# A change to a kernel

A Trainium2 kernel in raw Bass. Each change is traced through the code before it is run; then its result is given, and at the end why.

## The inputs

From the reference program:

~~~python
D_MODEL = 1024
BATCH = 1
SEQ = 1024
DEPTH = 1
DEC_BATCH = 8
DEC_SEQ = 8
PAST_LEN = 4096
PAGE_SIZE = 128
POOL_WIDTH = D_MODEL // 2
POOL_WINDOWS = (2, 4, 8, 16)
N_POOL_GROUPS = len(POOL_WINDOWS)
POOL_GROUP = POOL_WIDTH // N_POOL_GROUPS
POOL_STATE = max(POOL_WINDOWS) - 1
HEAD_DIM = 64
N_HEADS = (D_MODEL // 2) // HEAD_DIM
N_KV_HEADS = 2
GQA_GROUP = N_HEADS // N_KV_HEADS
WINDOW = 128
BLOCK = WINDOW
KV_BUF = min(WINDOW, PAST_LEN)
ATTN_WIDTH = N_HEADS * HEAD_DIM
KV_WIDTH = N_KV_HEADS * HEAD_DIM
ATTN_SCALE = HEAD_DIM ** -0.5
N_BRANCHES = 2
IN_WIDTH = POOL_WIDTH + ATTN_WIDTH + 2 * KV_WIDTH + N_BRANCHES * D_MODEL
SPLITS = (POOL_WIDTH, POOL_WIDTH + ATTN_WIDTH, POOL_WIDTH + ATTN_WIDTH + KV_WIDTH,
          POOL_WIDTH + ATTN_WIDTH + 2 * KV_WIDTH)
D_FF = 2816
CONV_WIDTH = 3
CONV_STATE = CONV_WIDTH - 1
EPS = 1e-6
kernel_name = "hybrid_pool_swa_sink_convffn_step"
_drawn_inputs = setup_inputs
def setup_inputs(seed: int = 0) -> dict:
    key = jax.random.key(seed)
    ks = jax.random.split(key, 20)
    def nrm(k, shape, scale):
        return jax.random.normal(k, shape, jnp.float32) * scale
    return {
        "x_prompt": nrm(ks[0], (BATCH, SEQ, D_MODEL), 1.0),
        "x_sample": nrm(ks[1], (DEC_BATCH, DEC_SEQ, D_MODEL), 1.0),
        "state_pool": nrm(ks[2], (DEPTH, DEC_BATCH, POOL_STATE, POOL_WIDTH), 1.0),
        "cache_k": nrm(ks[3], (DEPTH, DEC_BATCH, KV_BUF, N_KV_HEADS, HEAD_DIM), 1.0),
        "cache_v": nrm(ks[4], (DEPTH, DEC_BATCH, KV_BUF, N_KV_HEADS, HEAD_DIM), 1.0),
        "state_conv": nrm(ks[5], (DEPTH, DEC_BATCH, CONV_STATE, 2 * D_FF), 1.0),
        "g_mix": 1.0 + nrm(ks[6], (DEPTH, D_MODEL), 0.02),
        "w_in": nrm(ks[7], (DEPTH, D_MODEL, IN_WIDTH), D_MODEL ** -0.5),
        "w_pool_grp": nrm(ks[8], (DEPTH, N_POOL_GROUPS, POOL_GROUP, POOL_GROUP), POOL_GROUP ** -0.5),
        "pool_scale": 1.0 + nrm(ks[9], (DEPTH, POOL_WIDTH), 0.02),
        "sinks": nrm(ks[10], (DEPTH, N_HEADS), 0.5),
        "w_branch_pool": nrm(ks[11], (DEPTH, POOL_WIDTH, D_MODEL), POOL_WIDTH ** -0.5),
        "w_branch_attn": nrm(ks[12], (DEPTH, ATTN_WIDTH, D_MODEL), ATTN_WIDTH ** -0.5),
        "w_out": nrm(ks[13], (DEPTH, D_MODEL, D_MODEL), D_MODEL ** -0.5),
        "g_ffn": 1.0 + nrm(ks[14], (DEPTH, D_MODEL), 0.02),
        "w_up": nrm(ks[15], (DEPTH, D_MODEL, 2 * D_FF), D_MODEL ** -0.5),
        "conv_w": nrm(ks[16], (DEPTH, CONV_WIDTH, 2 * D_FF), CONV_WIDTH ** -0.5),
        "conv_b": nrm(ks[17], (DEPTH, 2 * D_FF), 0.01),
        "w_down": nrm(ks[18], (DEPTH, D_FF, D_MODEL), D_FF ** -0.5),
        "g_final": 1.0 + nrm(ks[19], (D_MODEL,), 0.02),
    }
def setup_inputs(seed=0):
    import zlib
    import numpy as np
    out = dict(_drawn_inputs(seed))
    spreads = {}
    factors = {'g_mix': 2.736,
     'pool_scale': 6.08,
     'sinks': 56.119,
     'g_ffn': 7.938,
     'conv_b': 21.942,
     'g_final': 8.091}
    for name, (base, spread) in spreads.items():
        noise = np.random.default_rng([zlib.crc32(name.encode()), seed]).standard_normal(out[name].shape)
        drawn = base * np.exp(spread * noise) if base else spread * noise
        out[name] = __import__('jax').numpy.asarray(drawn.astype(out[name].dtype))
    for name, factor in factors.items():
        out[name] = (out[name] * factor).astype(out[name].dtype)
    return out
~~~

## The kernel

This version passes the check below. Parts that the changes do not touch are left out, as marked.

~~~python
from contextlib import ExitStack
import concourse.bass as bass
from concourse import mybir
F32 = mybir.dt.float32
F32R = mybir.dt.float32r
ALU = mybir.AluOpType
ACT = mybir.ActivationFunctionType
AX = mybir.AxisListType
P = 128
D = 1024
SEQ = 1024
DEC_B, DEC_T = 8, 8
# ... lines 13 to 17 left out
PADS = slice(T, TP)
POOL_W = D // 2
NG = 4
PSTATE = 15
UEXT = PSTATE + SEQ + DEC_B * (PSTATE + DEC_T)
USAMP = PSTATE + SEQ
HD = 64
NQ = 4
WIN = 128
NBLK = SEQ // WIN
SCALE = HD ** -0.5
MASKED = -1e30
SKEYS = WIN + DEC_T
D_FF = 2816
NFF = D_FF // P
CSTATE = 2
SPACED = DEC_B * (CSTATE + DEC_T)
EXT_P = SPACED + CSTATE
EXT_S = EXT_P + SEQ
EXT = EXT_S + NSAMP
NCONV = EXT_S - CSTATE
NROW = CSTATE + CSTATE * DEC_B
EPS = 1e-6
NTILE = 9
TILE_ROWS = [P] * (SEQ // P) + [NSAMP]
X_PAIR = [(6, 7), (4, 5), (1, 2), (6, 7), (4, 5), (1, 2), (6, 7), (2, 5), (6, 7)]
X_FREED = {3: 1, 4: 2, 5: 3, 6: 4, 7: 6, 8: 7}
FILL_PIECES = [(0, 2 * P, 0, 0), (2 * P, 2 * P, 0, 2 * P), (4 * P, 2 * P, 1, 0), (6 * P, 2 * P + NSAMP, 2, 0)]
N_U, N_Q = 4, 4
CHUNK_V, CHUNK_K, CHUNK_GATE = 8, 9, 10
CHUNK_BRANCH = CHUNK_GATE + 16
CHUNK_OUT = CHUNK_BRANCH + KD
CHUNK_UP = CHUNK_OUT + KD
N_CHUNKS = CHUNK_UP + 2 * NFF
ENTRIES = ([("u", g) for g in range(4)] + [("q", 0), ("q", 1), ("pool", 0), ("q", 2), ("pool", 1), ("q", 3),
           ("v", 0), ("pool", 2), ("k", 0), ("pool", 3)])
FIRST_CHUNK = {"u": 0, "q": N_U, "v": CHUNK_V, "k": CHUNK_K}
FILL_GATE = len(ENTRIES)
FILL_BRANCH = FILL_GATE + 16
FILL_OUT = FILL_BRANCH + 2 * KD
# ... lines 58 to 63 stand in the diff
    return {0: 10, 1: 16}[s] if isinstance(s, int) and s < 2 else s * 2 + 17
AUX_SAMPLE = [(9, 11, 12, 13), (15, 17, 18, 19)]
AUX_X = 2 * 15 + 18
AUX_SSQ = AUX_X
AUX_RMS = AUX_SSQ + 1
HALF = 272
KH = KD // 2
NHALF = 2 * NFF
PRODUCT_OF = {"a11": "p1", "a12": "p2", "s4": "p3", "a22": "p4", "s1": "p5", "s2": "p6", "s3": "p7"}
SLOTS = list(PRODUCT_OF)
def slot_count(x, j):
    if j == 0:
        return ("a11", "s1", "a12", "s2", "s3", "a22", "s4").index(x) + 1
    return 7 * j + ("a11", "s2", "s1", "a12", "s3", "a22", "s4").index(x) + 1
def sum_count(x, j):
    if j == 0:
        return {"s1": 1, "s2": 2, "s3": 3, "s4": 4}[x]
    return 4 * j + {"s1": 1, "s2": 2, "s4": 3, "s3": 4}[x]
T4_FIRST, T4_LAST = 1, 2
T3_LOW = 2
THIRDS = [(0, NP), (NP, NP), (2 * NP, T - 2 * NP)]
GATE_CUTS = [(0, 416), (416, 416), (832, T - 832)]
SEG = 3 * P
PASSES = [(0, 1, 2), (3, 4, NTILE - 1), (5, 6, 7)]
ORDER = [j for tiles in PASSES for j in tiles]
PASS_AT = [(0, SEG), (SEG, 2 * P), (5 * P, SEG)]
PAIR = [(6, 7), (0, 2), (4, 5), (1, 3)]
DH = D // 2
# ... lines 92 to 102 left out
class Chain:
    def __init__(self, eng, sem):
        self.eng, self.sem, self.n = eng, sem, 0
    def link(self, ins):
        ins.then_inc(self.sem, 1)
        self.n = self.n + 1
        self.eng.wait_ge(self.sem, self.n)
# ... lines 110 to 113 left out
def hybrid_layer(nc, x_prompt, x_sample, state_pool, cache_k, cache_v, state_conv, g_mix, w_in, w_pool_grp,
# ... lines 115 to 126 left out
    wba_v = w_branch_attn[0].rearrange("(v c d) n -> v d c n", v=2, c=NQ)
# ... lines 128 to 135 left out
    with ExitStack() as ctx:
# ... lines 137 to 150 left out
                t = nc.alloc_sbuf_tensor_at(name, [P] + shape[1:], dt, offset=self.at)
                self.at += (n + 31) // 32 * 32
                assert self.at <= self.end, (name, self.at - self.end)
                return t
        ROW = TP * 4
        REG_H = region(16 * ROW)
        REG_M = region(16 * ROW)
        REG_UP = region(16384)
        REG_RAW = region(8192)
        REG_DN = region(24576)
        REG_MISC = region(22944)
        at = Place(REG_UP, 16384)
        up_hi = at("up_hi", [P, 2, KD, P], F32R)
        up_lo = at("up_lo", [P, 2, KD, P], F32R)
        raw = Place(REG_RAW, 8192)("raw", [P, 2, KD, P])
        at = Place(REG_MISC, 22944)
        ident = at("ident", [P, P])
        ssq = at("ssq", [P, NTILE])
        root = at("root", [P, NTILE])
        rstd = at("rstd", [P, NTILE])
        ssq2 = at("ssq2", [P, 3, NTILE])
        asamp = at("asamp", [P, NSAMP])
        gfin_b = Place(at.at, 4096)("gfin_b", [P, D])
        ones = at("ones", [P, P])
        cols = at("cols", [P, 4 * 2 * NFF + KD + NG])
        cw = cols[:, 0:8 * NFF].rearrange("p (a c) -> p a c", a=4)
        gffn = cols[:, 8 * NFF:8 * NFF + KD]
        pscale = cols[:, 8 * NFF + KD:8 * NFF + KD + NG]
# ... lines 179 to 185 stand in the diff
        sink_s = at("sink_s", [P, 2])
        sink_t = at("sink_t", [P, 2])
        smx = at("smx", [P, 4])
        snegm = at("snegm", [P, 4])
        ssum = at("ssum", [P, 4])
        sesink = at("sesink", [P, 4])
        sden = at("sden", [P, 4])
        srec = at("srec", [P, 4])
        wgrp = at("wgrp", [P, NG, P])
        vnew = at("vnew", [P, DEC_B, P])
        qblk_at = at.at
        qblk = at("qblk", [P, NQ, WIN])
        upack = at("upack", [P, NG, NSAMP])
        qpack = at("qpack", [P, DEC_B, NQ, DEC_T])
        sprob = at("sprob", [P, 2, SKEYS])
        sprob_c = at("sprob_c", [P, 2, P])
        sprob_n = at("sprob_n", [P, 2, P])
        sval = at("sval", [P, P])
        tmp = Place(qblk_at, 2048)
        rep8 = tmp("rep8", [P, 16, 8])
        rep4 = tmp("rep4", [P, 4, 4, 8])
        mask8 = tmp("mask8", [P, SKEYS])
        block_shape = [P, 2, KH, HALF]
        at = Place(late_at, 17696)
        t1_at = at.at
        t1_raw = at("t1_raw", block_shape)
        t1_lo = Place(t1_at, 8704)("t1_lo", block_shape, F32R)
        rms_at = at.at
# ... lines 214 to 218 left out
        at = Place(s12_at, 4096)
        s1_raw = at("s1_raw", [P, KH, P])
        s2_raw = at("s2_raw", [P, KH, P])
        at = Place(REG_DN, 24576)
# ... lines 223 to 237 left out
        at = Place(REG_H, 16 * ROW)
        h_hi = at("h_hi", [P, KD, TP], F32R)
        h_lo = at("h_lo", [P, KD, TP], F32R)
        at = Place(REG_H, 16 * ROW)
        ao_hi = at("ao_hi", [P, KD, TP], F32R)
        ao_lo = at("ao_lo", [P, KD, TP], F32R)
        at = Place(REG_H, 16 * ROW)
# ... lines 245 to 247 left out
        at = Place(REG_M, 16 * ROW)
        xtok = at("xtok", [P, NTILE, D])
        at = Place(REG_M, 16 * ROW)
        uext = at("uext", [P, NG, UEXT])
        qT = at("qT", [P, NQ, TP])
        kT = at("kT", [P, WIN + TP])
# ... lines 254 to 260 left out
        kcT = at("kcT", [P, DEC_B, WIN])
# ... lines 262 to 264 left out
        prob = at("prob", [P, NQ, 2 * WIN])
        probT_at = at.at
        probT = at("probT", [P, 2, NQ * P])
        kblk = at("kblk", [P, 2 * WIN])
# ... lines 269 to 275 left out
        at = Place(REG_M, 16 * ROW)
        mx_hi = at("mx_hi", [P, KD, TP], F32R)
        mx_lo = at("mx_lo", [P, KD, TP], F32R)
        at = Place(REG_M, 16 * ROW)
# ... lines 280 to 299 left out
        at = Place(REG_H, 16 * ROW)
# ... lines 301 to 313 left out
        at = Place(REG_DN, 24576)
# ... lines 315 to 317 left out
        at = Place(REG_DN + 2 * ROW, 24576 - 2 * ROW)
        gate_st = at("gate_st", [P, 2, TP])
        at = Place(REG_DN + 2 * ROW, 24576 - 2 * ROW)
# ... lines 321 to 327 left out
        at = Place(REG_DN, 24576)
# ... lines 329 to 331 left out
        aux = PS[:, 6:8, :].rearrange("p b n -> p (b n)")
# ... lines 333 to 386 left out
        d_done, smax_done, prob_done, ssmax_done, sprob_done = (sem("d_done"), sem("smax_done"), sem("prob_done"),
# ... lines 388 to 390 left out
        aux_free = sem("aux_free")
# ... lines 392 to 394 left out
        pool_step, const_done, uzero_done = sem("pool_step"), sem("const_done"), sem("uzero_done")
# ... lines 396 to 399 left out
        def samples(t, first, width):
            skip = width - DEC_T
            return t[:, first:first + DEC_B * width].rearrange("p (b w) -> p b w", b=DEC_B)[:, :, skip:width]
# ... lines 403 to 409 left out
        def _(sp):
# ... lines 411 to 416 left out
            def in_views(c):
                r = raw[:, c % 2]
                if N_U <= c < N_U + N_Q:
                    base = POOL_W + (c - N_U) * HD
                    return [(r[:, :, v * HD:(v + 1) * HD], win_v[:, :, base + v * NQ * HD:base + v * NQ * HD + HD])
# ... lines 422 to 452 left out
            with nc.allow_non_contiguous_dma(reason="eight sink logits"):
                sp.dma_start(sink_t[0:NQ, :], sinks[0].rearrange("(v c) -> c v", v=2)).then_inc(const_in, 16)
            sp.dma_start(cstate_dram, state_conv[0].rearrange("b r (c p) -> c (b r) p", p=P)).then_inc(cstate_moved, 16)
            sp.dma_start(pst[0:DEC_B * PSTATE, :], state_pool[0].rearrange("b r c -> (b r) c")).then_inc(const_in, 16)
# ... lines 457 to 463 left out
            sp.dma_start(pool_sample[0][:, 0:PSTATE - DEC_T], state_pool[0][:, DEC_T:PSTATE]).then_inc(dram_copy, 16)
            sp.dma_start(k_sample[0][:, 0:WIN - DEC_T], cache_k[0][:, DEC_T:WIN]).then_inc(dram_copy, 16)
            sp.dma_start(v_sample[0][:, 0:WIN - DEC_T], cache_v[0][:, DEC_T:WIN]).then_inc(dram_copy, 16)
# ... lines 467 to 486 left out
            for cg in range(4):
                if cg == 0:
                    sp.wait_ge(aux_free, AUX_U + 1)
                    sp.dma_start(pool_prompt[0, 0], uout_p[0:PSTATE, :]).then_inc(u_out, 16)
                    for b in range(DEC_B):
                        sp.dma_start(pool_sample[0][b, PSTATE - DEC_T:PSTATE],
                                     uout_s[b * DEC_T:(b + 1) * DEC_T, :]).then_inc(u_out, 16)
                if cg == 2:
                    sp.wait_ge(aux_free, AUX_K + 1)
                    sp.dma_start(k_prompt[0, 0].rearrange("t v d -> t (v d)"), kout_p[:, :]).then_inc(kv_out, 16)
                    for b in range(DEC_B):
                        sp.dma_start(k_sample[0][b, WIN - DEC_T:WIN].rearrange("t v d -> t (v d)"),
                                     kout_s[b * DEC_T:(b + 1) * DEC_T, :]).then_inc(kv_out, 16)
                load_chunk(CHUNK_GATE + cg, cg % 2, gate_views(cg, cg % 2))
            sp.wait_ge(aux_free, AUX_VNEW + 1)
            sp.dma_start(v_prompt[0, 0].rearrange("t v d -> t (v d)"), vtok[:, NBLK, :]).then_inc(kv_out, 16)
            sp.dma_start(v_sample[0][:, WIN - DEC_T:WIN].rearrange("b t v d -> t b (v d)"),
# ... lines 504 to 588 left out
            def load_row_act(s):
                p, k = s // NFF, s % NFF
                n = s % SLOTS_D
                first, width = PASS_AT[p]
# ... lines 593 to 601 left out
                if p == 1:
                    sp.dma_start(da_raw[n][:, 0:NSAMP], act_dram[k][:, SEQ:T]).then_inc(dw_in[n], 16)
                    sp.dma_start(da_raw[n][:, NSAMP:NSAMP + width], act_dram[k][:, first:first + width])\
                        .then_inc(dw_in[n], 16)
                else:
                    sp.dma_start(da_raw[n][:, :], act_dram[k][:, first:first + width]).then_inc(dw_in[n], 16)
# ... lines 608 to 669 left out
        def _(pe):
            def gemm(s, c, first_k, ks, rhs_hi, rhs_lo, hooks=None, ready=None, read=None, cuts=THIRDS):
                _, w_h, w_l = split_source(c)
                for n, k in enumerate(ks):
                    if ready:
                        ready(k)
                    for q, (w, x) in enumerate(((w_h, rhs_hi), (w_h, rhs_lo), (w_l, rhs_hi))):
                        if hooks and 3 * n + q in hooks:
                            hooks[3 * n + q]()
                        for piece, (first, width) in enumerate(cuts):
                            ins = pe.matmul(PS[:, 3 * s + piece, 0:width], w[:, first_k + n, :],
                                            x[:, k, first:first + width],
# ... lines 682 to 685 left out
            def aux_round(rnd, emit):
                pe.wait_ge(aux_free, rnd)
                emit().then_inc(aux_full, 1)
            def first_fill(c, piece, *quarters, hooks={}):
                first, width, bank, col = FILL_PIECES[piece]
                for k in [2 * n + i for n in quarters for i in range(2)]:
                    if 3 * k in hooks:
                        hooks[3 * k]()
                    for q, (w, x) in enumerate(((up_hi, h_hi), (up_hi, h_lo), (up_lo, h_hi))):
                        ins = pe.matmul(PS[:, 3 * c + bank, col:col + width], w[:, c, k, :], x[:, k, first:first + width],
# ... lines 696 to 706 left out
            pe.wait_ge(const_done, 1)
# ... lines 708 to 756 left out
            def turn_pool_states():
                n = DEC_B * PSTATE
# ... lines 759 to 765 left out
            def turn_u():
                pe.wait_ge(normed, 4)
                pe.wait_ge(u_packed, 1)
                for g in range(NG):
                    pe.transpose(aux[0:PSTATE, g * P:(g + 1) * P], uext[:, g, SEQ:SEQ + PSTATE], ident[:, :])
# ... lines 771 to 773 left out
            def turn_k():
                pe.wait_ge(normed, 10)
                pe.transpose(aux[:, 0:P], kT[:, SEQ:SEQ + WIN], ident[:, :])
                return pe.transpose(aux[0:NSAMP, 512:512 + P], kT[:, WIN + SEQ:WIN + T], ident[:, :])
# ... lines 778 to 788 left out
                     2: {12: (AUX_POOL, turn_pool_states)}, 3: {12: (AUX_KC, turn_cached_k)},
                     5: {12: (AUX_U, turn_u)}, 12: {15: (AUX_V, turn_v), 23: (AUX_VNEW, turn_new_v)}}
            for f, (kind, n) in enumerate(ENTRIES):
                if f >= 2:
                    pe.wait_ge(proj_done, f - 1)
                if kind == "pool":
                    pe.wait_ge(d_done, n + 1)
                    if n == 0:
                        pe.wait_ge(wgrp_in, 16)
                    for piece in range(3):
                        ins = pe.matmul(acc[f % 2][:, piece, :], wgrp[:, n, :], dT[:, piece * NP:(piece + 1) * NP],
                                        start=True, stop=True)
                    ins.then_inc(acc_full, 1)
                    continue
                c = FIRST_CHUNK[kind] + n
                if c == 0:
                    pe.wait_ge(x_lo, NTILE)
                    pe.wait_ge(const_done, 2)
                hooks = {k: (lambda r=r, e=e: aux_round(r, e)) for k, (r, e) in early.get(f, {}).items()}
                if f < 2:
                    first_fill(c, 3, 0, 1, 2, 3, hooks=hooks).then_inc(acc_full, 1)
                    continue
                pe.wait_ge(w_lo, c + 1)
                gemm(f % 2, c, 0, range(KD), h_hi, h_lo, hooks)
            def scores(n, h):
                def emit():
                    pe.wait_ge(qk_staged, n + 1)
                    for c in range(2):
# ... lines 817 to 830 stand in the diff
                    return ins
                return emit
            def values(n, s, half):
                def emit():
# ... lines 835 to 845 stand in the diff
                def emit():
                    for kv in range(2):
                        v = slice(kv * HD, (kv + 1) * HD)
                        for i in range(4):
                            b = 4 * h + i
                            q = qpack[v, b].rearrange("p c t -> p (c t)")
                            rows = slice(32 * i, 32 * i + 32)
                            pe.matmul(aux[rows, kv * 512:kv * 512 + WIN], q, kcT[v, b, :], start=True, stop=True)
                            ins = pe.matmul(aux[rows, kv * 512 + WIN:kv * 512 + SKEYS], q,
                                            kT[v, WIN + SEQ + b * DEC_T:WIN + SEQ + (b + 1) * DEC_T],
                                            start=True, stop=True)
                    return ins
                return emit
            def sample_turn(h):
                def emit():
                    pe.wait_ge(sprob_done, h + 1)
                    for kv in range(2):
                        pe.transpose(aux[:, kv * 512:kv * 512 + P], sprob[:, kv, 0:WIN], ident[:, :])
                        ins = pe.transpose(aux[0:DEC_T, kv * 512 + P:kv * 512 + 2 * P], sprob[:, kv, WIN:SKEYS],
                                           ident[:, :])
                    return ins
                return emit
            def sample_values(h):
                def emit():
                    for part in range(2):
                        for kv in range(2):
                            v = slice(kv * HD, (kv + 1) * HD)
                            for i in range(4):
                                b = 4 * h + i
                                col = slice(32 * i, 32 * i + 32)
# ... lines 876 to 887 left out
            def gate_block(n, first, last):
                for kv in range(2):
# ... lines 890 to 893 left out
                    if not (first and kv == 0):
# ... lines 895 to 903 left out
                    if first:
# ... lines 905 to 916 left out
                    next_scores = 23 if first else 18
                    if kv == 0:
                        at_k(next_scores, aux_scores(s + 1), scores(n, 1))
                    elif not last:
                        at_k(next_scores, aux_scores(s + 1), scores(n + 1, 0))
                    gemm(kv, c, 0, range(KD), h_hi, h_lo, hooks, read=h_read if last and kv else None, cuts=GATE_CUTS)
            aux_round(aux_scores(0), scores(0, 0))
# ... lines 924 to 1047 left out
            def half_row(s, j, h):
# ... lines 1049 to 1051 left out
                w = slice(h * DH, (h + 1) * DH)
# ... lines 1053 to 1071 left out
            def banks_ready(pos):
                if pos == 0:
                    pe.wait_ge(aux_free, AUX_RMS + 2)
# ... lines 1075 to 1132 left out
        def x_banks(j, rows):
            a, b = X_PAIR[j]
            if b == a + 1:
                return [(slice(0, KD), PS[:, a:b + 1, :].rearrange("p b (k t) -> p (b k) t", k=4)[:, :, 0:rows])]
            return [(slice(4 * n, 4 * n + 4), PS[:, bank, :].rearrange("p (k t) -> p k t", k=4)[:, :, 0:rows])
                    for n, bank in enumerate((a, b))]
        def copy_pieces(copy, dst, first, samp, width, s):
            copy(dst[:, first:first + 2 * NP].rearrange("p (a n) -> p a n", a=2), acc[s][:, 0:2, :])
            copy(dst[:, first + 2 * NP:first + SEQ], acc[s][:, 2, 0:SEQ - 2 * NP])
            return copy(samples(dst, samp, width),
                        acc[s][:, 2, SEQ - 2 * NP:T - 2 * NP].rearrange("p (b t) -> p b t", b=DEC_B))
        def copy_first(copy, dst, first, samp, width, s):
            copy(dst[:, first:first + 4 * P], PS[:, 3 * s, :])
            copy(dst[:, first + 4 * P:first + 6 * P], PS[:, 3 * s + 1, 0:2 * P])
            copy(dst[:, first + 6 * P:first + SEQ], PS[:, 3 * s + 2, 0:2 * P])
# ... lines 1148 to 1152 left out
        def _(act):
# ... lines 1154 to 1167 left out
            act.wait_ge(const_done, 1)
# ... lines 1169 to 1189 left out
            x_squares(3)
            x_split(4)
            x_squares(4)
            x_split(5)
            x_split(6)
            x_squares(5)
            x_squares(6)
            x_split(7)
            x_squares(7)
            x_split(8)
            x_squares(8)
            x_roots()
            for f, (kind, n) in enumerate(ENTRIES):
                act.wait_ge(acc_full, f + 1)
                if kind == "u":
                    ins = (copy_first if f < 2 else copy_pieces)(copy, uext[:, n, :], PSTATE, USAMP, PSTATE + DEC_T, f % 2)
                elif kind == "q":
                    ins = copy(pieces(qT[:, n, :]), acc[f % 2])
                elif kind == "k":
                    ins = copy(pieces(kT[:, WIN:WIN + TP]), acc[f % 2])
                elif kind == "v":
                    ins = copy(pieces(vT[:, :]), acc[f % 2])
                else:
                    ins = act.activation(pieces(uext[:, n, 0:TP]), acc[f % 2], ACT.Copy, scale=pscale[:, n:n + 1])
                ins.then_inc(proj_done, 1)
                if kind != "pool":
                    c = FIRST_CHUNK[kind] + n + 2
# ... lines 1217 to 1224 stand in the diff
                act.wait_ge(ssmax_done, h + 1)
                for kv in range(2):
                    act.activation(sprob[:, kv, :], sprob[:, kv, :], ACT.Exp, bias=snegm[:, kv:kv + 1],
                                   accum_out=ssum[:, kv:kv + 1])
                act.activation(sesink[:, 0:2], sesink[:, 0:2], ACT.Exp).then_inc(sexp_done, 1)
            def gate_block(n, first, last):
                for kv in range(2):
                    if first:
                        sample_exps(kv)
                    if not (last and kv):
                        exps(n * 2 + (kv + 1))
                    else:
                        for k in range(4):
                            branch_input(k)
                    act.wait_ge(proj_done, n * 2 + (FILL_GATE + kv + 1))
                    act.activation(gate_st[:, kv, :], gate_st[:, kv, :], ACT.Sigmoid).then_inc(gate_done, 1)
                    split_hi(kv, n * 2 + (CHUNK_GATE + 2), not last)
            def branch_input(k):
                if k < KD - 1:
                    act.wait_ge(h_read, k + 1)
                copy(ao_hi[:, k, :], uext[:, k, 0:TP] if k < 4 else qT[:, k - 4, :]).then_inc(ao_hi_done, 1)
            exps(0)
            gate_block(0, True, False)
            with act.Fori(0, 6) as i:
                gate_block(i + 1, False, False)
            gate_block(7, False, True)
            act.wait_ge(vals_taken, 16)
# ... lines 1252 to 1292 left out
            FIRST, LAST = slice(0, KH - 1), slice(KH - 1, KH)
# ... lines 1294 to 1353 left out
            act.wait_ge(aux_free, AUX_SSQ + 1)
# ... lines 1355 to 1364 left out
            copy(rms_row[:, 0:SEQ], aux[:, 0:SEQ]).then_inc(aux_free, 1)
            act.wait_ge(aux_full, AUX_RMS + 2)
            copy(rms_row[:, SEQ:T], aux[:, 0:NSAMP]).then_inc(aux_free, 1)
            def first_tap(j, val):
# ... lines 1369 to 1377 left out
                act.activation(dst[:, :], ext[:, 2 * (j % 2) + val, 2:2 + NCONV], ACT.Identity, bias=cw[:, 3, ch:ch + 1],
# ... lines 1379 to 1443 left out
            def y_squares(n):
                j, rows = SQUARES[n], TILE_ROWS[SQUARES[n]]
                cols, part = slice(0, D), 0
                if n >= NTILE - 1:
                    part = n - (NTILE - 1)
                    cols = slice(part * DH, (part + 1) * DH)
# ... lines 1450 to 1457 left out
            def y_root(g):
                tiles = slice(*RMS_GROUPS[g])
# ... lines 1460 to 1490 left out
        def _(dve):
            chain = Chain(dve, dve_step)
            link = chain.link
# ... lines 1494 to 1497 left out
            def x_split(j):
                rows = TILE_ROWS[j]
                dve.wait_ge(x_hi, j + 1)
                col = slice(j * P, j * P + rows)
# ... lines 1502 to 1504 left out
            def inverse_root(rows, tiles):
                a, b, c = (t[0:rows, tiles] for t in (rstd, root, ssq))
                link(dve.reciprocal(a, b))
                link(dve.tensor_tensor(b, a, a, ALU.mult))
                link(dve.tensor_tensor(b, b, c, ALU.mult))
                link(dve.tensor_scalar(b, b, -0.5, 1.5, ALU.mult, ALU.add))
                link(dve.tensor_tensor(a, a, b, ALU.mult))
# ... lines 1512 to 1516 left out
            link(dve.tensor_copy(gcol[:, :], PS[:, 3, 0:KD]))
# ... lines 1518 to 1528 left out
            link(dve.reciprocal(rstd[:, :], root[:, :]))
            link(dve.tensor_tensor(root[:, :], rstd[:, :], rstd[:, :], ALU.mult))
            link(dve.tensor_tensor(root[:, :], root[:, :], ssq[:, :], ALU.mult))
            link(dve.tensor_scalar(root[:, :], root[:, :], -0.5, 1.5, ALU.mult, ALU.add))
# ... lines 1533 to 1539 left out
            def norm(kind, n):
                dve.wait_ge(proj_done, ENTRIES.index((kind, n)) + 1)
                if kind == "u":
                    if n == 0:
                        dve.wait_ge(rms1_in, 16)
                    body = uext[:, n, PSTATE:PSTATE + SEQ]
                    dve.tensor_tensor(body, body, rms1[:, 0:SEQ], ALU.mult)
                    part = samples(uext[:, n, :], USAMP, PSTATE + DEC_T)
# ... lines 1548 to 1550 left out
                row = qT[:, n, 0:T] if kind == "q" else kT[:, WIN:WIN + T] if kind == "k" else vT[:, 0:T]
# ... lines 1552 to 1554 left out
            def pool_group(g):
# ... lines 1556 to 1560 left out
                for level in range(g + 1):
                    dst = (sum_a, sum_b)[level % 2]
                    lo, step = (2 << level) - 1, 1 << level
                    link(dve.tensor_tensor(dst[:, lo:UEXT], src[:, lo:UEXT], src[:, lo - step:UEXT - step], ALU.add))
# ... lines 1565 to 1567 left out
                link(dve.scalar_tensor_tensor(dT[:, 0:SEQ], src[:, PSTATE:PSTATE + SEQ], 1.0 / w,
                                              u[:, PSTATE:PSTATE + SEQ], ALU.mult, ALU.subtract))
                link(dve.tensor_tensor(dT[:, 0:w - 1], src[:, PSTATE:PSTATE + w - 1], rcount[:, 0:w - 1], ALU.mult))
                link(dve.tensor_tensor(dT[:, 0:w - 1], dT[:, 0:w - 1], u[:, PSTATE:PSTATE + w - 1], ALU.subtract))
                dve.scalar_tensor_tensor(dT[:, SEQ:T].rearrange("p (b t) -> p b t", b=DEC_B),
                                         samples(src, USAMP, PSTATE + DEC_T), 1.0 / w,
                                         samples(u, USAMP, PSTATE + DEC_T), ALU.mult, ALU.subtract).then_inc(d_done, 1)
            for f, (kind, n) in enumerate(ENTRIES):
                if f == 0:
# ... lines 1577 to 1579 left out
                    dve.tensor_copy(sink_s[:, :], aux[:, 768:770]).then_inc(aux_free, 1)
                elif f == 1:
                    take(AUX_CONV)
                    dve.tensor_copy(cstate[:, :, :], aux[:, 0:2 * NFF * 16].rearrange("p (c s) -> p c s", s=16))\
                        .then_inc(aux_free, 1)
                elif f == 2:
                    take(AUX_POOL)
                    for g in range(NG):
                        dst = uext[:, g, USAMP:UEXT].rearrange("p (b w) -> p b w", b=DEC_B)[:, :, 0:PSTATE]
                        src = aux[:, g * P:g * P + DEC_B * PSTATE].rearrange("p (b w) -> p b w", b=DEC_B)
                        ins = dve.tensor_copy(dst, src)
                    ins.then_inc(aux_free, 1)
                elif f == 3:
                    take(AUX_KC)
                    dve.tensor_copy(kcT[:, :, :], aux[:, :].rearrange("p (b t) -> p b t", b=DEC_B)).then_inc(aux_free, 1)
                elif f == 4:
                    dve.wait_ge(uzero_done, 1)
                    dve.wait_ge(aux_free, AUX_POOL + 1)
                    dve.wait_ge(x_spilled[0], 16 * KH)
                    dve.wait_ge(x_spilled[1], 16 * KH)
                    link(dve.memset(dT[:, PADS], 0.0))
                    norm("u", 3)
                    pool_group(0)
                elif f == 5:
                    take(AUX_U)
                    dve.tensor_copy(uout_p[0:PSTATE, :], aux[0:PSTATE, 0:POOL_W])
                    dve.tensor_copy(uout_s[0:NSAMP, :], aux[0:NSAMP, 512:1024]).then_inc(aux_free, 1)
                elif f == 12:
                    take(AUX_V)
                    dve.tensor_copy(vtok[:, 1:1 + NBLK, :], aux[:, :].rearrange("p (n d) -> p n d", n=NBLK)).then_inc(aux_free, 1)
                    take(AUX_VNEW)
                    dve.tensor_copy(vnew[0:DEC_T, :, :], aux[0:DEC_T, :].rearrange("p (b d) -> p b d", b=DEC_B))\
                        .then_inc(aux_free, 1)
# ... lines 1613 to 1632 left out
            def score_max(rnd, scores, msk, out, sink, g, done):
                dve.wait_ge(aux_full, rnd + 1)
                n = out.shape[-1]
                def view(t):
                    return t.rearrange("p (v c) -> p v c", v=2) if g == NQ else t
                dve.scalar_tensor_tensor(out, scores, SCALE, msk.unsqueeze(1).to_broadcast([P, g, n]), ALU.mult, ALU.add)\
                    .then_inc(aux_free, 1)
                dve.wait_ge(aux_free, rnd + 1)
                link(dve.tensor_reduce(smx[:, 0:g], out, AX.X, ALU.max))
                link(dve.tensor_tensor(view(smx[:, 0:g]), view(smx[:, 0:g]), sink, ALU.max))
                link(dve.tensor_scalar(snegm[:, 0:g], smx[:, 0:g], -1.0, None, ALU.mult))
                dve.tensor_tensor(view(sesink[:, 0:g]), sink, view(snegm[:, 0:g]), ALU.add).then_inc(done, 1)
            def normalise(out, g, done):
                link(dve.tensor_tensor(sden[:, 0:g], ssum[:, 0:g], sesink[:, 0:g], ALU.add))
                link(dve.reciprocal(srec[:, 0:g], sden[:, 0:g]))
                dve.tensor_tensor(out, out, srec[:, 0:g].unsqueeze(2).to_broadcast([P, g, out.shape[-1]]), ALU.mult)\
                    .then_inc(done, 1)
            def take_new_k():
                take(AUX_K)
                dve.tensor_copy(kout_p[:, :], aux[:, 0:P])
                dve.tensor_copy(kout_s[0:NSAMP, :], aux[0:NSAMP, 512:512 + P]).then_inc(aux_free, 1)
            def scale_gate(n, kv, first):
                dve.wait_ge(acc_full, n * 2 + (FILL_GATE + kv + 1))
                if first:
                    if kv == 0:
                        dve.wait_ge(proj_done, FILL_GATE)
                        dve.memset(gate_st[:, :, PADS], 0.0)
                else:
                    dve.wait_ge(gate_out[kv], n * 16)
                dve.tensor_tensor(gate_st[:, kv, 0:2 * 416].rearrange("p (a n) -> p a n", a=2),
                                  PS[:, 3 * kv:3 * kv + 2, 0:416],
                                  rms1[:, 0:2 * 416].rearrange("p (a n) -> p a n", a=2), ALU.mult)
# ... lines 1665 to 1685 stand in the diff
                score_max(r_s, banks[:, :, 0:SKEYS], smask[:, :], sprob[:, :, :], sink_s[:, :], 2, ssmax_done)
                if h:
                    split_lo(0, CHUNK_GATE + 3)
                take_probs(h)
                dve.wait_ge(sexp_done, h + 1)
                normalise(sprob[:, :, :], 2, sprob_done)
                take_values(0, h)
                take(r_t)
                dve.tensor_copy(sprob_c[:, :, :], banks[:, :, 0:P])
                dve.tensor_copy(sprob_n[0:DEC_T, :, :], banks[0:DEC_T, :, P:2 * P]).then_inc(aux_free, 1)
                take(r_v)
                dve.tensor_copy(sval[:, :].rearrange("p (v d) -> p v d", v=2), banks[:, :, 0:HD]).then_inc(aux_free, 1)
                take(r_o)
                first = SEQ + 4 * h * DEC_T
                dve.tensor_copy(qT[:, :, first:first + 4 * DEC_T].rearrange("p c (i t) -> p i c t", i=4),
                                aux[:, 0:P].rearrange("p (i c t) -> p i c t", i=4, c=NQ)).then_inc(aux_free, 1)
            def branch_input_low(k):
                dve.wait_ge(ao_hi_done, k + 1)
                dve.tensor_tensor(ao_lo[:, k, :], uext[:, k, 0:TP] if k < 4 else qT[:, k - 4, :],
                                  ao_hi[:, k, :].bitcast(F32), ALU.subtract).then_inc(ao_lo_done, 1)
            def gate_block(n, first, last):
                for kv in range(2):
                    if first:
                        sample_part(kv)
                    else:
                        take_probs(n * 2 + kv)
                        split_lo(1 - kv, n * 2 + (CHUNK_GATE + 2 + kv))
                        if last and kv:
                            branch_input_low(0)
                            branch_input_low(1)
                        take_values(n, kv)
                    def behind():
                        scale_gate(n, kv, first)
# ... lines 1719 to 1729 stand in the diff
                gate_block(i + 1, False, False)
            chain.leave(6, 10)
            gate_block(7, False, True)
            for k in range(2, KD):
                branch_input_low(k)
                if k == 4:
                    split_lo(1, CHUNK_BRANCH + 2)
            def mix(m, half):
                dve.wait_ge(gate_in[half], (m - half) * 16 + 32)
                for b in range(2):
                    dve.wait_ge(acc_full, m * 2 + (FILL_BRANCH + b + 1))
                    g = pieces(gates[:, half, b, :])
                    dve.tensor_tensor(g, acc[b], g, ALU.mult).then_inc(acc_free, 1)
                dve.wait_ge(acc_free, m * 2 + 2)
                dve.tensor_tensor(gates[:, half, 0, :], gates[:, half, 0, :], gates[:, half, 1, :], ALU.add)\
                    .then_inc(mix_sum, 1)
                split_lo(half, m + (CHUNK_BRANCH + 3))
                dve.wait_ge(mix_hi_done, m + 1)
                dve.tensor_tensor(mx_lo[:, bass.ds(m, 1), :], gates[:, half, 0:1, :],
                                  mx_hi[:, bass.ds(m, 1), :].bitcast(F32), ALU.subtract).then_inc(mix_lo_done, 1)
            with dve.Fori(0, 4) as i:
                for half in range(2):
                    mix(i * 2 + half, half)
            def split_slot_lo(x, j):
                dve.wait_ge(slot_hi, slot_count(x, j))
                src = {"a11": raw[:, 0, 0:KH], "a12": raw[:, 0, KH:KD], "a22": raw[:, 1, KH:KD], "s1": s1_raw[:, :, :],
                       "s2": s2_raw[:, :, :], "s3": s3_raw[:, :, :], "s4": s4_raw[:, :, :]}[x]
# ... lines 1757 to 1787 left out
            def second_differences(m):
                k = m - KH
                dve.wait_ge(yg_done, m + 1)
                link(dve.tensor_tensor(y_quarter(y, k, 1), y_quarter(y, m, 1), y_quarter(y, k, 1), ALU.subtract))
# ... lines 1792 to 1798 left out
            FIRST, LAST = slice(0, KH - 1), slice(KH - 1, KH)
            FIRST2, LAST2 = slice(KH, KD - 1), slice(KD - 1, KD)
# ... lines 1801 to 1859 left out
            def mean_squares(rnd):
                take(rnd)
                dve.tensor_scalar(ssq[:, 0:NTILE - 1], aux[:, 0:NTILE - 1], 1.0 / D, EPS, ALU.mult, ALU.add)
                dve.tensor_scalar(ssq[0:NSAMP, NTILE - 1:NTILE], aux[0:NSAMP, NTILE - 1:NTILE], 1.0 / D, EPS,
                                  ALU.mult, ALU.add).then_inc(aux_free, 1)
            def columns(q, n):
                first = EXT_P + (2 * (q % 2) + n) * HALF
                return slice(first, first + HALF)
# ... lines 1868 to 1893 left out
            inverse_root(P, slice(0, NTILE))
# ... lines 1895 to 1904 left out
            def scale_rows(j, val):
# ... lines 1906 to 1911 left out
                if j == 0:
                    dve.wait_ge(aux_free, AUX_RMS + 2)
# ... lines 1914 to 1932 left out
            def row_lo(s):
# ... lines 1934 to 1936 left out
                if s // NFF == 1:
                    dve.tensor_tensor(da[n][:, SEG:SEG + NSAMP], da_raw[n][:, 0:NSAMP],
                                      da[n][:, SEG - NSAMP:SEG].bitcast(F32), ALU.subtract)
                    tiles = slice(NSAMP, NSAMP + 2 * P)
# ... lines 1941 to 1991 left out
            def add_y(j, h):
# ... lines 1993 to 1995 left out
                cols = slice(h * DH, (h + 1) * DH)
# ... lines 1997 to 2006 left out
            def y_mean(g):
                tiles = slice(*RMS_GROUPS[g])
                rows = NSAMP if g == 2 else P
                dve.wait_ge(ysq_done, (3, 5, 6, 7, 8, 10)[g])
                if g == 5:
                    link(dve.tensor_tensor(ssq2[:, 0, tiles], ssq2[:, 0, tiles], ssq2[:, 1, tiles], ALU.add))
                dve.tensor_scalar(ssq[0:rows, tiles], ssq2[0:rows, 0, tiles], 1.0 / D, EPS, ALU.mult, ALU.add)\
                    .then_inc(yms_done, 1)
            def y_inverse(g):
                dve.wait_ge(yroot_done, g + 1)
                inverse_root(NSAMP if g == 2 else P, slice(*RMS_GROUPS[g]))
            def final_scale(j, cols=slice(0, D), last=True):
# ... lines 2019 to 2062 left out
            final_scale(5)
            y_mean(4)
            add_y(7, 0)
            y_inverse(4)
            add_y(7, 1)
            final_scale(6, slice(0, DH), last=False)
            y_mean(5)
            final_scale(6, slice(DH, D))
            y_inverse(5)
            final_scale(7, slice(0, DH))
            final_scale(7, slice(DH, D))
        @block.gpsimd
        def _(pool):
            chain = Chain(pool, pool_step)
            link = chain.link
            def select(t, compare, fill, base, pattern, mult):
                return pool.affine_select(out=t, in_=t, compare_op=compare, fill=fill, base=base, pattern=pattern,
                                          channel_multiplier=mult)
            pool.memset(ident[:, :], 0.0)
            pool.memset(ssq[:, :], 1.0)
            link(pool.memset(ones[:, :], 1.0))
            select(ident[:, :], ALU.not_equal, 1.0, 0, [[-1, P]], 1).then_inc(const_done, 1)
            for t in (h_hi, h_lo):
                pool.memset(t[:, :, PADS].bitcast(F32), 0.0)
            pool.memset(kT[:, 0:WIN], 0.0)
            pool.memset(rep8[0:8, :, :], 0.0)
            pool.memset(rep4[0:4, :, :, :], 0.0)
            pool.memset(mask8[0:8, :], 0.0)
# ... lines 2091 to 2104 stand in the diff
            pool.wait_ge(aux_full, AUX_CONST + 1)
            link(pool.memset(vtok[:, 0, :], 0.0))
            pool.wait_ge(normed, 4)
            for g in range(NG):
                ins = pool.tensor_copy(upack[:, g, :].rearrange("p (b t) -> p b t", b=DEC_B),
                                       samples(uext[:, g, :], USAMP, PSTATE + DEC_T))
            ins.then_inc(u_packed, 1)
            def stage_qk(n, rnd):
                pool.wait_ge(aux_full, rnd + 1)
                pool.wait_ge(uzero_done, 1)
                pool.tensor_copy(qblk[:, :, :], qT[:, :, bass.ds(n * WIN, WIN)])
                pool.tensor_copy(kblk[:, :], kT[:, bass.ds(n * WIN, 2 * WIN)]).then_inc(qk_staged, 1)
            def stage_v(n, used):
                if used is not None:
                    pool.wait_ge(vals_full, used)
                    pool.wait_ge(const_done, 2)
                pool.tensor_copy(vblk[:, :, :], vtok[:, bass.ds(n, 2), :]).then_inc(v_staged, 1)
            pool.wait_ge(normed, 9)
            for b in range(DEC_B):
                pool.tensor_copy(qpack[:, b, :, :], qT[:, :, SEQ + b * DEC_T:SEQ + (b + 1) * DEC_T])
            pool.tensor_copy(qblk[:, :, :], qT[:, :, 0:WIN])
            pool.wait_ge(normed, 10)
            pool.tensor_copy(kblk[:, :], kT[:, 0:2 * WIN]).then_inc(qk_staged, 1)
            pool.wait_ge(aux_free, AUX_V + 1)
            stage_v(0, None)
            stage_qk(1, aux_scores(1))
            stage_v(1, 2)
            with pool.Fori(0, 6) as i:
                stage_qk(i + 2, aux_scores(i * 2 + 3))
# ... lines 2134 to 2178 left out
_OUTS = [(1, SEQ, D), (DEC_B, DEC_T, D), (1, 1, PSTATE, POOL_W), (1, 1, WIN, 2, HD), (1, 1, WIN, 2, HD),
         (1, 1, CSTATE, 2 * D_FF), (1, DEC_B, PSTATE, POOL_W), (1, DEC_B, WIN, 2, HD), (1, DEC_B, WIN, 2, HD),
# ... lines 2181 to 2197 left out
~~~

## The check

Each version is built for the chip and then run in the instruction-level simulator with its race detector on. The run must end, and the outputs must be finite and agree with the reference within bounds. A version can fail by a data race, a semaphore race, a deadlock, NaN or inf, wrong values, a read of memory that it has not written, or a refusal by the build. The simulator fills memory that was never written with NaN and refuses most reads of bytes that still belong to an earlier tile.

## Change 1, to the kernel above

~~~diff
--- before.py
+++ after.py
@@ -58,6 +58,10 @@
 FILL_FFN = FILL_OUT + KD
 AUX_CONST, AUX_CONV, AUX_POOL, AUX_KC, AUX_U, AUX_V, AUX_VNEW = range(7)
 AUX_K = 8
+def key_blocks(n):
+    return (1,) if isinstance(n, int) and n == 0 else (0, 1)
+def first_step(s):
+    return isinstance(s, int) and s < 2
 def aux_scores(s):
     return {0: 7, 1: 14, 2: 20}[s] if isinstance(s, int) and s < 3 else s * 2 + 16
 def aux_turn(s):
@@ -179,7 +183,6 @@
         cstate = at("cstate", [P, 2 * NFF, DEC_B * CSTATE])
         late_at = at.at
         mask = at("mask", [P, 2 * WIN])
-        mask_first = at("mask_first", [P, 2 * WIN])
         smask = at("smask", [P, SKEYS])
         rcount = at("rcount", [P, 16])
         sink_b = at("sink_b", [P, 8])
@@ -817,14 +820,15 @@
                         for kv in range(2):
                             v = slice(kv * HD, (kv + 1) * HD)
                             slot = 2 * kv + c
-                            ins = pe.matmul(aux[:, slot * 2 * WIN:(slot + 1) * 2 * WIN], qblk[v, 2 * h + c, :],
-                                            kblk[v, :], start=True, stop=True)
+                            keys = key_blocks(n)[0] * WIN
+                            ins = pe.matmul(aux[:, slot * 2 * WIN + keys:(slot + 1) * 2 * WIN], qblk[v, 2 * h + c, :],
+                                            kblk[v, keys:2 * WIN], start=True, stop=True)
                     return ins
                 return emit
             def turn_probs(s):
                 def emit():
                     pe.wait_ge(prob_done, s + 1)
-                    for b in range(2):
+                    for b in (1,) if first_step(s) else (0, 1):
                         for c in range(NQ):
                             ins = pe.transpose(aux[:, (b * NQ + c) * P:(b * NQ + c + 1) * P],
                                                prob[:, c, b * WIN:(b + 1) * WIN], ident[:, :])
@@ -835,11 +839,11 @@
                     pe.wait_ge(v_staged, n + 1)
                     pe.wait_ge(aux_free, aux_turn(s) + 1)
                     pe.wait_ge(proj_done, s + FILL_GATE)
-                    for b in range(2):
+                    for b in key_blocks(n):
                         for kv in range(2):
                             v = slice(kv * HD, (kv + 1) * HD)
                             ins = pe.matmul(vals[half][v, :], vblk[:, b, v], probT[:, b, kv * 2 * P:(kv + 1) * 2 * P],
-                                            start=(b == 0), stop=(b == 1))
+                                            start=(b == key_blocks(n)[0]), stop=(b == 1))
                     ins.then_inc(vals_full, 1)
                 return emit
             def sample_scores(h):
@@ -1217,8 +1221,9 @@
                     split_hi(c % 2, c - c % 2, True)
             def exps(s):
                 act.wait_ge(smax_done, s + 1)
+                keys = slice(WIN if first_step(s) else 0, 2 * WIN)
                 for c in range(NQ):
-                    act.activation(prob[:, c, :], prob[:, c, :], ACT.Exp, bias=snegm[:, c:c + 1],
+                    act.activation(prob[:, c, keys], prob[:, c, keys], ACT.Exp, bias=snegm[:, c:c + 1],
                                    accum_out=ssum[:, c:c + 1])
                 act.activation(sesink[:, :], sesink[:, :], ACT.Exp).then_inc(exp_done, 1)
             def sample_exps(h):
@@ -1665,21 +1670,24 @@
                 dve.tensor_tensor(gate_st[:, kv, 2 * 416:T], PS[:, 3 * kv + 2, 0:T - 2 * 416], rms1[:, 2 * 416:T], ALU.mult)\
                     .then_inc(proj_done, 1)
             def softmax(s, h, msk, behind=None):
-                score_max(aux_scores(s), aux[:, :].rearrange("p (c n) -> p c n", c=NQ), msk, prob[:, :, :],
+                keys = slice(WIN if first_step(s) else 0, 2 * WIN)
+                score_max(aux_scores(s), aux[:, :].rearrange("p (c n) -> p c n", c=NQ)[:, :, keys], msk[:, keys], prob[:, :, keys],
                           sink_b[:, :].rearrange("p (v h c) -> p h v c", v=2, h=2)[:, h], NQ, smax_done)
                 if isinstance(s, int) and s == 0:
                     take_new_k()
                 if behind:
                     behind()
                 dve.wait_ge(exp_done, s + 1)
-                normalise(prob[:, :, :], NQ, prob_done)
+                normalise(prob[:, :, keys], NQ, prob_done)
             def take_values(n, h):
                 dve.wait_ge(vals_full, n * 2 + h + 1)
                 dve.tensor_copy(qT[:, 2 * h:2 * h + 2, bass.ds(n * WIN, WIN)],
                                 vals[h].rearrange("p (c t) -> p c t", c=2)).then_inc(vals_taken, 1)
             def take_probs(s):
                 dve.wait_ge(aux_full, aux_turn(s) + 1)
-                dve.tensor_copy(probT[:, :, :], aux[:, :].rearrange("p (b n) -> p b n", b=2)).then_inc(aux_free, 1)
+                first = 1 if first_step(s) else 0
+                dve.tensor_copy(probT[:, first:2, :], aux[:, :].rearrange("p (b n) -> p b n", b=2)[:, first:2, :])\
+                    .then_inc(aux_free, 1)
             def sample_part(h):
                 r_s, r_t, r_v, r_o = AUX_SAMPLE[h]
                 banks = aux[:, :].rearrange("p (v n) -> p v n", v=2)
@@ -1719,11 +1727,11 @@
                         if not last:
                             scale_weights(kv, n * 2 + (CHUNK_GATE + 2))
                     if not (last and kv):
-                        softmax(n * 2 + (kv + 1), (kv + 1) % 2, (mask_first if first and kv == 0 else mask)[:, :], behind)
+                        softmax(n * 2 + (kv + 1), (kv + 1) % 2, mask, behind)
                     else:
                         scale_gate(n, kv, first)
             dve.wait_ge(u_out, 16 * 9)
-            softmax(0, 0, mask_first[:, :])
+            softmax(0, 0, mask)
             gate_block(0, True, False)
             with dve.Fori(0, 6) as i:
                 chain.enter(i, 10)
@@ -2091,14 +2099,13 @@
             pool.memset(mask[:, :], 0.0)
             for t in range(PSTATE):
                 pool.memset(rcount[:, t:t + 1], 1.0 / (t + 1))
-            link(pool.memset(mask_first[:, 0:WIN], MASKED))
+            link(pool.memset(rcount[:, PSTATE:16], 0.0))
             select(rep8[0:8], ALU.not_equal, 1.0, 0, [[0, 16], [1, 8]], -1)
             select(rep4[0:4], ALU.not_equal, 1.0, 0, [[0, 4], [1, 4], [0, 8]], -1)
             link(select(mask8[0:8, :], ALU.is_ge, MASKED, 0, [[1, SKEYS]], -1))
             select(mask8[0:8, :], ALU.is_ge, MASKED, WIN, [[-1, SKEYS]], 1)
             link(select(mask[:, :], ALU.is_ge, MASKED, 0, [[1, 2 * WIN]], -1))
-            link(select(mask[:, :], ALU.is_ge, MASKED, WIN, [[-1, 2 * WIN]], 1))
-            pool.tensor_copy(mask_first[:, WIN:2 * WIN], mask[:, WIN:2 * WIN]).then_inc(const_done, 1)
+            select(mask[:, :], ALU.is_ge, MASKED, WIN, [[-1, 2 * WIN]], 1).then_inc(const_done, 1)
             pool.wait_ge(xt_full, NTILE)
             pool.wait_ge(x_sq, NTILE)
             pool.memset(uext[:, :, 0:PSTATE], 0.0).then_inc(uzero_done, 1)
~~~

### Trace

1. Hunks in order.
 - Constants: adds `key_blocks(n)` and `first_step(s)`.
 - Allocation: drops `mask_first` (1024 bytes per partition), so `smask` and everything after it moves down.
 - PE `scores`, `turn_probs`, `values`: for block 0 only key block 1 is computed, transposed and multiplied (`aux` banks 6 and 7, `vals`).
 - ACT `exps`: narrows `prob` to `keys`.
 - DVE `softmax`, `take_probs`: narrow `aux`, `prob`, `msk` and `probT`.
 - DVE calls pass the handle `mask`.
 - Pool: the linked memset of `mask_first` becomes a memset of `rcount[:, 15:16]`, the last copy goes, and the second `mask` select carries `const_done`.

2. Do the two predicates agree on which rounds are first? A softmax step is s = 2n + h, so n = 0 gives s = 0 and 1. PE issues `scores(0, 0)` up front and `scores(n, 1)` in `gate_block` with n = 0, so both use keys = 128. DVE calls `softmax(0, 0, mask)` and, at kv = 0 of the first block, `softmax(1, 1, ...)`. At kv = 1 it calls s = 2, matching PE's `scores(n + 1, 0)` with n = 1, full width. In the loops `i + 1` is no Python int, so both predicates take the full form. The last block has n = 7 and s = 14 and 15, also full. The `turn_probs` and `values` call sites are left out; their parameters are the same n and s.

3. Scores for n = 0. Slot 0 writes `aux` columns 128:256, slot 1 384:512, slot 2 640:768, slot 3 896:1024. Each stays in one bank, 128 fp32 wide. The moving operand `kblk[v, 128:256]` is 128 wide and holds `kT[:, 128:256]`, the first 128 real keys, since the first WIN columns are padding. Does DVE read a column not written in this round? It reads `aux` viewed as `(c n)`, then `[:, :, 128:256]`: exactly those four ranges.

4. `score_max` shapes. `out` is `prob[:, :, 128:256]`, so n = 128; `msk[:, keys]` is [P, 128], broadcast to [P, 4, 128]; `scores` is the same shape. One PSUM tensor input and one SBUF input is legal. For s = 2, keys is 0:256, msk is [P, 256]. Passing the handle is harmless, because it is indexed inside `softmax` before `unsqueeze`.

5. Values of the softmax. The old mask made block 0's keys -1e30, whose exponent is 0, and the maximum also includes the sink. Dropping them leaves maximum and sum unchanged. Row p keeps column 128 + p under both selects of `mask`, so no row is empty. The old second half of `mask_first` was a copy of `mask[:, 128:256]`, now read directly.

6. `exps(0)` and `exps(1)` touch `prob[:, c, 128:256]`, all written by `score_max` and ordered by `smax_done`. `normalise` takes 128 from `out.shape[-1]`. The DVE links stay three in `score_max` and two in `normalise`, ten per loop trip for two softmaxes, as `chain.enter(i, 10)` counts.

7. `turn_probs(0)` writes `aux[:, 512:1024]`, bank 7 only, from `prob[:, c, 128:256]`. `take_probs(0)` copies `[:, 1:2, :]` of the `(b n)` view: columns 512:1024, into `probT[:, 1]`. The sample path calls `take_probs(h)` with h = 0, 1, which are the same first steps. At s = 2 both halves are written and copied. Each round still has one `aux_full` and one `aux_free` increment, because the loop over c issues an instruction and `ins` exists.

8. `values(0, ...)`: b takes only 1; start is `1 == key_blocks(0)[0]`, true, and stop is true. Is there accumulation on stale bits? No: the sole matmul per kv overwrites. The two kv outputs lie on partitions 0:64 and 64:128, different quadrants, so by the Trainium skill's PSUM page one's flag cannot clear the other's bits. `vblk[:, 1]` and `probT[:, 1]` are written. `vals_full` is still raised by the last matmul. For n >= 1, start holds at b = 0 only.

9. Pool constants. The replaced memset was linked so that earlier memsets of `rep8`, `rep4`, `mask8`, `mask` finish before the in-place selects. The new one covers `rcount` column 15, which the loop over t (0 to 14) does not write. Each Pool core takes instructions in order and completion needs all eight cores (the Trainium skill, GPSIMD page), so waiting on this last memset covers the earlier ones. Column 15 is never used: reads reach w - 1 <= 15 columns, 0:15.

10. The removed link. It separated the second `mask` select from the copy that read `mask`; that copy is gone. The link on the first `mask` select remains, which the in-place second select needs. `const_done` still totals 2, and the instruction raising it is the last writer of `mask`; the second `mask8` select precedes the linked first `mask` select. The Pool chain's later targets come from Python's `self.n`, so a missing link shortens them consistently. DVE's first `mask` read follows PE's `const_done` 2 wait through `acc_full`, `proj_done` and `aux_full`.

11. The moved layout. Offsets from `late_at`, after: `mask` 0, `smask` 1024, `wgrp` 1920 to 3968, `vnew` to 8064, `qblk` to 10112, `upack` to 11136, `qpack` to 12160, the sample buffers to 15808; before, 16832. Space shrinks. The first overlay, `t1_raw`, covers 0 to 8704. Before, `qblk` began at 9088, outside it; now it overlaps from 8064 to 8704. Can `t1_raw` be written while PE still reads `qblk`? Its writer is in left-out lines. Its [P, 2, KH, HALF] shape fits a sum over the mixed activations, which exist only after the branch fills; those follow the last scores on PE, whose matmuls finish in order. No printed line shows an earlier writer.

12. Another overlay: `rep8`, `rep4`, `mask8` sit at `qblk_at` and use 1568 of its 2048 bytes, moving along with `qblk`. Pool waits for `aux_full` at `AUX_CONST + 1` before staging into `qblk`, so the constant round has read them. `gfin_b` spans `ones`, `cols`, `cstate`: 512 + 768 + 2816 = 4096 bytes, ending at `late_at`, which has not moved.

13. Weighing: every narrowed write has an equally narrowed reader, counts are unchanged, and the dropped half contributed zero. The riskiest new access is DVE reading `mask[:, 128:256]` straight after the final select with no copy behind it; `.then_inc(const_done, 1)` on that select closes it. What remains is the overlay shift under `t1_raw`, with its writer out of view. The forecast is that the version passes.

Verdict before the run: it passes the check (chance of passing: 88 in 100).

### Result

The version passed the check.

## Why change 1 passed

A near version failed with a data race:

~~~text
RaceCondition: Single-core race (core 0)
READ(rep8_83) without proper synchronization with prior op WRITE(rep8_83) which is Pool instruction #13, but this READ is only synchronized with Pool instructions through #7.
Prior Instruction I-13399 :  PL Memset out=[dt.float32@rep8_83_set:[[128, 8], [1, 128]]] mode=Const constant=0 
Current Instruction I-13418 :  PL TensorScalarAffineSelect out=[dt.float32@rep8_83_set:[[128, 8], [1, 128]]] in=[R[Pool_val_1065353216_13419], dt.float32@rep8_83_set:[[128, 8], [1, 128]]] base=0 pattern=[[0, 16], [1, 8]] channel_multiplier=-1 compare_op=AluOpType.not_equal fill_value=nan 
~~~

From that version to this one:

~~~diff
--- before.py
+++ after.py
@@ -2100,4 +2100,5 @@
             for t in range(PSTATE):
                 pool.memset(rcount[:, t:t + 1], 1.0 / (t + 1))
+            link(pool.memset(rcount[:, PSTATE:16], 0.0))
             select(rep8[0:8], ALU.not_equal, 1.0, 0, [[0, 16], [1, 8]], -1)
             select(rep4[0:4], ALU.not_equal, 1.0, 0, [[0, 4], [1, 4], [0, 8]], -1)
~~~

The easiest place to break was the Pool constant setup. The old `link(pool.memset(mask_first[:, 0:WIN], MASKED))` filled a buffer that the change drops. It was also the only printed wait between the memsets of `rep8`, `rep4` and `mask8` and the first in-place select on each; the selects on `mask` also stand behind the linked first select on `mask8`.

The change puts `link(pool.memset(rcount[:, PSTATE:16], 0.0))` in the same place. `link` adds an increment to that memset, and `self.eng.wait_ge(self.sem, self.n)` holds the Pool queue for it. Column 15 of `rcount` is never needed, since reads stop at `w - 1`, at most 15 columns. The line matters for its wait.

The near version lacks only this line. Its message names `READ(rep8_83)` by the select I-13418 against the Memset I-13399, Pool instruction #13, with synchronisation only through #7. The rule comes from the message: a Pool read of another Pool instruction's output needs a wait or an explicit drain, program order not being enough. The GPSIMD page requires that wait when a different core wrote the partitions. `rep8[0:8]` starts at 0 and stays on core 0 in both instructions, so the page does not settle chip harm for that pair. No chip was run.

The narrowed block 0 also holds: writers and readers use the same `keys`, and `start=(b == key_blocks(n)[0])` opens the group.

The trace in hindsight. Step 9 decided it: it found that the replaced memset was linked so that the earlier memsets finish before the selects, and that the new one keeps this. The near version's message confirms it for `rep8`. Step 13 named the `mask` read as riskiest; that access is closed, but the link was the place shown to break. 

Step 2 rested on left-out call sites of `turn_probs` and `values`. Step 11 guessed at the writer of `t1_raw`, which now overlaps `qblk` from 8064 to 8704. The pass settles both for the simulator, not for the chip.

To carry over. When a change removes a buffer's initialisation on the Pool engine, check whether that instruction also carried the wait that orders earlier memsets before in-place selects, and that a linked instruction still stands there.
